# A change to a kernel

A Trainium2 kernel in raw Bass. Each change is traced through the code before it is run; then its result is given, and at the end why.

## The inputs

From the reference program:

~~~python
D_MODEL = 1024
BATCH = 1
SEQ = 1024
DEPTH = 1
CHUNK = 64
MIX_WIDTH = D_MODEL
ATTN_WIDTH = MIX_WIDTH // 2
SSM_WIDTH = MIX_WIDTH - ATTN_WIDTH
HEAD_DIM = 64
N_HEADS = ATTN_WIDTH // HEAD_DIM
Q_BLOCK = 128
SSM_GROUP = 16
N_SSM_GROUPS = SSM_WIDTH // SSM_GROUP
SSM_STATE = 64
DT_MIN = 1e-3
DT_MAX = 1e-1
IN_WIDTH = 3 * ATTN_WIDTH + N_HEADS + SSM_WIDTH
N_EXPERTS = 32
TOP_K = 4
D_FF = D_MODEL
SWIGLU_LIMIT = 7.0
SWIGLU_ALPHA = 1.702
MOE_BLOCK = 128
PLE_DIM = 256
NORM_EPS = 1e-5
kernel_name = "hymba_s5_fox_moe_ple_encoder"
~~~

The reference program's inputs, by name, type and shape:

~~~text
x: float32 [1, 1024, 1024]
p: float32 [1, 1, 1024, 256]
norm_mix_g: float32 [1, 1024]
w_in: float32 [1, 1024, 2056]
b_f: float32 [1, 8]
lam_re: float32 [1, 32, 64]
lam_im: float32 [1, 32, 64]
log_dt: float32 [1, 32]
b_re: float32 [1, 32, 64, 16]
b_im: float32 [1, 32, 64, 16]
c_re: float32 [1, 32, 16, 64]
c_im: float32 [1, 32, 16, 64]
d_skip: float32 [1, 512]
w_glu: float32 [1, 512, 512]
b_glu: float32 [1, 512]
attn_out_g: float32 [1, 512]
ssm_out_g: float32 [1, 512]
w_out: float32 [1, 1024, 1024]
norm_ffn_g: float32 [1, 1024]
w_router: float32 [1, 1024, 32]
b_router: float32 [1, 32]
w_gu: float32 [1, 32, 1024, 2048]
b_gu: float32 [1, 32, 2048]
w_dn: float32 [1, 32, 1024, 1024]
b_dn: float32 [1, 32, 1024]
norm_ple_g: float32 [1, 1024]
w_ple_gate: float32 [1, 1024, 1024]
w_ple_proj: float32 [1, 256, 1024]
norm_final_g: float32 [1024]
~~~

## The kernel

This version passes the check below. Parts that the changes do not touch are left out, as marked.

~~~python
from contextlib import ExitStack
import math
import numpy as np
import concourse.bass as bass
from concourse import mybir
ALU = mybir.AluOpType
ACT = mybir.ActivationFunctionType
F32 = mybir.dt.float32
BF16 = mybir.dt.bfloat16
I32 = mybir.dt.int32
U32 = mybir.dt.uint32
AX_X = mybir.AxisListType.X
P = 128
D = 1024
T = 1024
KT = D // P
HEADS, DH = 8, 64
QT = T // P
CH = 8
NCH = T // CH
SSW = 512
SC = 16
NG = SSW // SC
GP = NG // 2
NB = 4
GB = GP // NB
E = 32
TOPK = 4
W = 256
FT = 8
MAXPASS = E + T * TOPK // W
ROWS = T * TOPK
EPS = 1e-5
WIDTHS = (96, 128, 160, 192, 224, 256)
NEG = -1e30
O_GMIX, O_GFFN, O_GPLE, O_GATT, O_GSSM, O_BGLU = 0, 8, 16, 24, 28, 32
O_LR, O_LI, O_LDT = 36, 52, 68
O_BR, O_BI, O_CR, O_CI = 84, 340, 596, 852
N_SMALL = 1108
O_ID, O_TRI, O_IOTA, O_PIDX, O_MA, O_MB = 0, 128, 256, 288, 289, 417
N_CONST = 545
PROJ = ([("u", t) for t in range(8)] + [("v", t) for t in range(8)] + [("f", n) for n in range(2)]
        + [("k", m, n) for m in range(4) for n in range(2)] + [("q", m, n) for m in range(4) for n in range(2)])
PIECES = [(k, b) for b in range(NB) for k in ("prep", "state", "out")]
PIECE_AFTER = {}
# ... lines 46 to 51 left out
def causal_units(h):
    s1 = [("s1", h, i, c) for i in range(QT) for c in range((i * P) // 512 + 1)]
    s2 = [("s2", h, k, c) for k in range(QT) for c in range(2 if (QT - k) * P > 512 else 1)]
    return s1, s2
def build(nc, x_cm, x_tm, pT, small, consts, b_f, d_skipT, b_router, gfin, w_in, w_glu, w_out,
          w_router, w_gu, w_dn, b_exp, w_ple_gate, w_ple_proj, out, hs, ys):
    with ExitStack() as ctx:
        sem = {}
        def S(name):
            if name not in sem:
                sem[name] = ctx.enter_context(nc.semaphore(name))
            return sem[name]
        base = (nc.sbuf_base + 127) // 128 * 128
        R_Q = base
        R_H = R_Q + 32768
        R_K = R_H + 32768
        R_V = R_K + 32768
        R_PT = R_V + 16640
        R_U = R_PT + 18432
        R_S = R_U + 16384
        R_C = R_S + 48640
        cursor = [R_C]
        def at(name, shape, dt, offset):
            return nc.alloc_sbuf_tensor_at(name, shape, dt, offset=offset)
        def sb(name, shape, dt=F32):
            size = int(np.prod(shape[1:])) * (2 if dt == BF16 else 4)
            t = at(name, shape, dt, cursor[0])
            cursor[0] += (size + 31) // 32 * 32
            return t
        ps = ctx.enter_context(nc.psum_tensor("ps", [P, 8, 512], F32))
        cst = sb("cst", [P, O_MA])
        par = sb("par", [P, N_SMALL])
        ident = cst[:, O_ID:O_ID + P]
# ... lines 85 to 104 left out
        passrow = sb("passrow", [1, (MAXPASS + 1) * 4], I32)
# ... lines 106 to 125 left out
        vA = at("vA", [P, QT, HEADS, DH + 1], F32, R_V)
        pT_e = at("pT_e", [P, 36, P], F32, R_PT)
# ... lines 128 to 185 left out
        xg = at("xg", [P, 2, D], F32, o); o += 8192
        xT = at("xT", [P, KT, W], F32, o); o += 8192
        actT = at("actT", [P, FT, W], F32, o); o += 8192
        yb = at("yb", [P, 2, D], F32, o); o += 8192
        yT = at("yT", [P, 2, W], F32, o); o += 2048
# ... lines 191 to 211 left out
        units += s1 + s2
        for h in range(HEADS):
            if h + 1 < HEADS:
                a, b = causal_units(h + 1)
                units += a + b
        unit_no = {n: i for i, n in enumerate(units)}
        kind_no = {}
        for kind in ("s1", "s2"):
            for i, n in enumerate([x for x in units if x[0] == kind]):
                kind_no[n] = i
        N1 = N2 = 12
        def pt_off(k):
            return sum(QT - a for a in range(k))
        block = ctx.enter_context(nc.Block())
        @block.sync
        def _(sp):
            for k in range(KT):
                sp.dma_start(hT[:, k, :], x_cm[:, k, :]).then_inc(S(f"in_ld{k}"), 16)
            sp.dma_start(w_u[:, :, :], w_in[:, :, 1544:2056]).then_inc(S("wu_ld"), 16)
            sp.dma_start(w_v[:, :, :], w_in[:, :, 1024:1536]).then_inc(S("wv_ld"), 16)
            sp.dma_start(wf[:, :, :], w_in[:, :, 1536:1544]).then_inc(S("wf_ld"), 16)
# ... lines 233 to 235 left out
            def toeplitz(b):
                sp.wait_ge(S("kd_ready"), b + 1)
                for t in range(CH):
                    sp.dma_start(toep[SC * t:SC * t + SC, :, SC * t:P], ksb[:, :, 0:P - SC * t]).then_inc(S("tp_ld"), 16)
# ... lines 240 to 251 left out
            sp.dma_start(wglu[:, :, :], w_glu).then_inc(S("wglu_ld"), 16)
            sp.wait_ge(S("s2_mm"), N2 * HEADS)
            sp.dma_start(x1[:, :, :], x_tm).then_inc(S("x1_ld"), 16)
            sp.wait_ge(S("pv_mm"), 2 * HEADS)
            sp.dma_start(wout[:, :, :], w_out).then_inc(S("wout_ld"), 16)
            sp.wait_ge(S("gt_mm"), 8)
            sp.dma_start(wr[:, :, :], w_router).then_inc(S("wr_ld"), 16)
            sp.wait_ge(S("tab_ready"), 1)
            sp.dma_start(passrow[0:1, :], passtab[0:MAXPASS + 1, :]).then_inc(S("tab_ld"), 16)
            sp.wait_ge(S("tab_ld"), 16)
            npass = sp.value_load(passrow[0:1, 3:4], min_val=T * TOPK // W, max_val=MAXPASS)
            def wait_at(name, value):
                sp.wait_ge(S(name), value)
                sp.sem_inc(S("sp_passed"), 1)
            def table(b):
                e = sp.value_load(passrow[0:1, bass.ds(4 * b, 1)], min_val=0, max_val=E - 1)
                return e
            def gu_chunk(e, f):
                sp.dma_start(wg[:, f], w_gu[bass.ds(e, 1), f].rearrange("o p k g m -> (o p) k g m")).then_inc(S(f"in_ld{f}"), 16)
            def dn_chunk(e, d):
                sp.dma_start(wd[:, d], w_dn[bass.ds(e, 1), d].rearrange("o p k m -> (o p) k m")).then_inc(S(f"dn_ld{d}"), 16)
            def rows(b):
                r0 = sp.value_load(passrow[0:1, bass.ds(4 * b + 1, 1)], min_val=0, max_val=ROWS)
                n = sp.value_load(passrow[0:1, bass.ds(4 * b + 2, 1)], min_val=0, max_val=W)
                with sp.If(n > P):
                    sp.dma_start(xg[:, :, :], hs[bass.ds(r0, W), :].rearrange("(a p) d -> p a d", p=P)).then_inc(S("rows_ld"), 16)
                with sp.Else():
                    sp.dma_start(xg[:, 0, :], hs[bass.ds(r0, P), :]).then_inc(S("rows_ld"), 16)
            sp.wait_ge(S("rt_mm"), 8)
            sp.wait_ge(S("rt_evac"), 8)
            e0 = table(0)
            for f in range(FT):
                gu_chunk(e0, f)
            for d in range(KT):
                dn_chunk(e0, d)
            sp.wait_ge(S("sc_ld"), 16 * (8 * TOPK + 1))
            sp.wait_ge(S("cleared"), 9)
            rows(0)
            sp.wait_ge(S("xp_mm"), 4)
            rows(1)
            with sp.Fori(1, npass) as b:
                e = table(b)
                for f in range(FT):
                    wait_at("gu_mm", b * FT - FT + f + 1)
                    gu_chunk(e, f)
                for d in range(KT):
                    wait_at("dn_mm", b * KT - KT + d + 1)
                    if d == 0:
                        wait_at("xp_mm", 4 * b + 4)
                        rows(b + 1)
                    dn_chunk(e, d)
            wait_at("gu_mm", npass * FT)
            sp.dma_start(wpg[:, :, :], w_ple_gate).then_inc(S("wp_ld"), 16)
            sp.dma_start(wpp[:, :, :], w_ple_proj).then_inc(S("wp_ld"), 16)
            sp.dma_start(ppT[:, :, :, :], pT).then_inc(S("wp_ld"), 16)
            sp.dma_start(gf[:, :], gfin).then_inc(S("wp_ld"), 16)
            for t in range(8):
                sp.wait_ge(S("o_ready"), t + 1)
# ... lines 310 to 313 left out
        def _(pool):
            g = nc.gpsimd
            chain = [0]
            def link(ins):
                chain[0] += 1
                ins.then_inc(S("pool_chain"), 1)
                pool.wait_ge(S("pool_chain"), chain[0])
            pool.dma_start(par[:, :], small).then_inc(S("small_ld"), 16)
            pool.dma_start(cst[:, :], consts[:, 0:O_MA]).then_inc(S("small_ld"), 16)
            pool.dma_start(masks[:, :], consts[:, O_MA:N_CONST]).then_inc(S("small_ld"), 16)
# ... lines 324 to 338 left out
            def bc(a, n):
                return a.unsqueeze(2).to_broadcast([P, GB, n, SC])
            def bt(a, n):
                return a.unsqueeze(3).to_broadcast([P, GB, n, SC])
# ... lines 343 to 394 left out
            pool.wait_ge(S("slots_ready"), 1)
            pool.dma_start(hs[ROWS:ROWS + W, :].rearrange("(p a) d -> p a d", a=2), hn[:, 0:2, :]).then_inc(S("sc_ld"), 16)
            for t in range(8):
                for k in range(TOPK):
                    g.indirect_dma_start(hs[:, :], bass.IndirectOffsetOnAxis(ap=slots[:, t * TOPK + k:t * TOPK + k + 1], axis=0),
                                         hn[:, t, :], None).then_inc(S("sc_ld"), 16)
            pool.wait_ge(S("tab_ld"), 16)
            pool.wait_ge(S("sc_ld"), 16 * (8 * TOPK + 1))
            npass = pool.value_load(passrow[0:1, 3:4], min_val=T * TOPK // W, max_val=MAXPASS)
            e0 = pool.value_load(passrow[0:1, 0:1], min_val=0, max_val=E - 1)
            pool.dma_start(bin_[:, :], b_exp[bass.ds(e0, 1)].rearrange("o p c -> (o p) c")).then_inc(S("be_ld"), 16)
            pool.sem_inc(S("y_free"), 1)
            def wait_at(name, value):
                pool.wait_ge(S(name), value)
                pool.sem_inc(S("pool_passed"), 1)
            with pool.Fori(0, npass) as b:
                e = pool.value_load(passrow[0:1, bass.ds(4 * b + 4, 1)], min_val=0, max_val=E - 1)
                r0 = pool.value_load(passrow[0:1, bass.ds(4 * b + 1, 1)], min_val=0, max_val=ROWS)
                n = pool.value_load(passrow[0:1, bass.ds(4 * b + 2, 1)], min_val=0, max_val=W)
                wait_at("be_used", b + 1)
                pool.dma_start(bin_[:, :], b_exp[bass.ds(e, 1)].rearrange("o p c -> (o p) c")).then_inc(S("be_ld"), 16)
                wait_at("y_evac", b * KT + KT + 2)
                with pool.If(n > P):
                    pool.dma_start(ys[bass.ds(r0, W), :].rearrange("(a p) d -> p a d", p=P), yb[:, :, :]).then_inc(S("y_st"), 16)
                with pool.Else():
                    pool.dma_start(ys[bass.ds(r0, P), :], yb[:, 0, :]).then_inc(S("y_st"), 16)
                pool.wait_ge(S("y_st"), b * 16 + 16)
                pool.sem_inc(S("y_free"), 1)
            wait_at("be_ld", npass * 16 + 16)
            for t in range(8):
                if t >= 2:
                    pool.wait_ge(S("yg_used"), t - 1)
                for k in range(TOPK):
                    g.indirect_dma_start(yg[:, t % 2, k, :], None, ys[0:ROWS, :],
                                         bass.IndirectOffsetOnAxis(ap=slots[:, t * TOPK + k:t * TOPK + k + 1], axis=0)
                                         ).then_inc(S(f"yg_ld{t % 2}"), 16)
        @block.scalar
        def _(act):
# ... lines 433 to 440 left out
            act.wait_ge(S("small_ld"), 96)
            a.activation(cf[:, 0, :], par[:, O_LDT:O_LDT + GP], ACT.Exp).then_inc(S("dt_ready"), 1)
            act.wait_ge(S("ang_ready"), 1)
            a.activation(cf[:, 2, :], cf[:, 1, :], ACT.Exp)
# ... lines 445 to 447 left out
            def piece(kind, b):
                if kind == "prep":
                    act.wait_ge(S("ut_mm"), b + 1)
                    a.activation(ugT[:, :, :], ps[:, 0:2, :].rearrange("p b (s j) -> p (b s) j", j=NCH), ACT.Copy).then_inc(S("ut_evac"), 1)
                    act.wait_ge(S("bt_mm"), b + 1)
                    a.activation(bm_r[:, :, :], ps[:, 6, :].rearrange("p (s j) -> p s j", j=P), ACT.Copy)
                    a.activation(bm_i[:, :, :], ps[:, 7, :].rearrange("p (s j) -> p s j", j=P), ACT.Copy).then_inc(S("bt_evac"), 1)
                    act.wait_ge(S("kk_mm"), b + 1)
                    a.activation(ksb[:, :, :].rearrange("p (g s) j -> p s g j", s=2), ps[0:SC, 0:2, :].rearrange("p s (g j) -> p s g j", j=NCH), ACT.Copy).then_inc(S("k_evac"), 1)
                if kind == "out":
                    act.wait_ge(S("sy_mm"), b + 1)
# ... lines 459 to 462 left out
            for i, un in enumerate(PROJ):
# ... lines 464 to 466 left out
                if un[0] == "u":
                    a.activation(u[:, :, un[1], :], ps[:, bank, :].rearrange("p (g c) -> p g c", c=SC), ACT.Copy).then_inc(S("pj_evac"), 1)
                elif un[0] == "v":
                    a.activation(vA[:, un[1], :, 0:DH], ps[:, bank, :].rearrange("p (h d) -> p h d", d=DH), ACT.Copy).then_inc(S("pj_evac"), 1)
                elif un[0] == "f":
                    if un[1] == 1:
                        act.wait_ge(S("lf_in"), 1)
                        a.activation(azf[:, :], azf[:, :], ACT.Exp, scale=-1.0).then_inc(S("act_chain"), 1)
                        act.wait_ge(S("act_chain"), 1)
                        a.activation(azf[:, :], azf[:, :], ACT.Ln, bias=1.0).then_inc(S("lf_out"), 1)
# ... lines 477 to 491 left out
            def exps(h):
                for un in causal_units(h)[1]:
                    n = kind_no[un]
                    _, _, k, c = un
                    q0, q1 = k * P + 512 * c, min(T, k * P + 512 * c + 512)
                    act.wait_ge(S("s2_mm"), n + 1)
                    dst = pT_e[:, pt_off(k) + 4 * c:pt_off(k) + 4 * c + (q1 - q0) // P, :].rearrange("p b q -> p (b q)")
                    a.activation(dst, ps[:, unit_no[un] % 4, 0:q1 - q0], ACT.Exp).then_inc(S("exp_done"), 1)
            for h in range(HEADS):
                exps(h)
                if h == 3:
                    act.wait_ge(S("gel_in"), 1)
                    a.activation(gel[:, :, :, :].rearrange("p g t c -> p (g t c)"), gel[:, :, :, :].rearrange("p g t c -> p (g t c)"), ACT.Tanh, scale=math.sqrt(2 / math.pi)).then_inc(S("gel_th"), 1)
            for t in range(8):
                act.wait_ge(S("gt_mm"), t + 1)
                a.activation(gT[:, :, t * P:t * P + P], ps[:, t % 4, :].rearrange("p (c j) -> p c j", c=4), ACT.Copy).then_inc(S("gt_evac"), 1)
            for n in range(8):
                co, hf = n // 2, n % 2
                act.wait_ge(S("gl_mm"), n + 1)
                a.activation(sgl[:, n % 2, :], ps[:, 4 + n % 2, :], ACT.Sigmoid, bias=par[:, O_BGLU + co:O_BGLU + co + 1]).then_inc(S("gl_sig"), 1)
                act.wait_ge(S("gl_out"), n + 1)
                a.activation(sqs[:, co, hf * 512:hf * 512 + 512], osg[:, n % 2, :], ACT.Square)
                a.activation(ssmT[:, co, hf * 512:hf * 512 + 512], osg[:, n % 2, :], ACT.Copy,
                             scale=par[:, O_GSSM + co:O_GSSM + co + 1]).then_inc(S("ssm_ready"), 1)
            act.wait_ge(S("pv_evac"), 2 * HEADS)
            for i in range(QT):
                a.activation(attnT[:, i // 2, 512 * (i % 2):512 * (i % 2) + 512], attn[:, i, :], ACT.Square, accum_out=ssum[:, i:i + 1]).then_inc(S("as_ready"), 1)
# ... lines 519 to 528 left out
            def ffn_norm(t):
                act.wait_ge(S("x1_ready"), t + 1)
                a.activation(hn[:, t, :], x1[:, t, :], ACT.Square, accum_out=ssum[:, t:t + 1]).then_inc(S("fs_ready"), 1)
                act.wait_ge(S("fm_ready"), t + 1)
                a.activation(ssum[:, t:t + 1], ssum[:, t:t + 1], ACT.Sqrt).then_inc(S("fd_ready"), 1)
            def router_in(t):
                act.wait_ge(S("ht_mm"), t + 1)
                for k in range(KT):
                    ins = a.activation(h2T[:, t % 2, k, :], ps[:, 4 + k // 4, (k % 4) * P:(k % 4) * P + P], ACT.Copy,
                                       scale=par[:, O_GFFN + k:O_GFFN + k + 1])
                ins.then_inc(S("ht_evac"), 1)
            for t in range(8):
                ffn_norm(t)
                router_in(t)
            act.wait_ge(S("top_ready"), 1)
            a.activation(ex4[:, :, :], ex4[:, :, :], ACT.Exp).then_inc(S("ge_ready"), 1)
            act.wait_ge(S("tab_ld"), 16)
            npass = act.value_load(passrow[0:1, 3:4], min_val=T * TOPK // W, max_val=MAXPASS)
            def xt_evac(j, count):
                act.wait_ge(S("xp_mm"), count)
                for q in range(2):
                    k = 2 * j + q
                    ins = a.activation(xT[:, k, :], ps[:, 6 + j % 2, q * W:q * W + W], ACT.Copy,
                                       scale=par[:, O_GFFN + k:O_GFFN + k + 1])
                ins.then_inc(S("xt_evac"), 1)
            act.wait_ge(S("sc_ld"), 16 * (8 * TOPK + 1))
            for j in range(4):
                xt_evac(j, j + 1)
            act.sem_inc(S("y_evac"), 2)
            with act.Fori(0, npass) as b:
                for f in range(FT):
                    act.wait_ge(S("g_ready"), b * FT + f + 1)
                    a.activation(sg[:, f % 2, :], gb[:, f % 2, :], ACT.Sigmoid, scale=1.702).then_inc(S("sig_ready"), 1)
                for j in range(4):
                    xt_evac(j, b * 4 + 4 + j + 1)
                act.wait_ge(S("y_free"), b + 1)
                for d in range(KT):
                    act.wait_ge(S("yt_mm"), b * KT + d + 3)
                    a.activation(yb[:, :, d * P:d * P + P], ps[:, 4 + d % 2, 0:W].rearrange("p (a d) -> p a d", a=2),
                                 ACT.Copy).then_inc(S("y_evac"), 1)
            def ple_norm(t):
                act.wait_ge(S("x2_ready"), t + 1)
                a.activation(sqj[:, :], x1[:, t, :], ACT.Square, accum_out=ssum[:, t:t + 1]).then_inc(S("ps_ready"), 1)
                act.wait_ge(S("pm_ready"), t + 1)
                a.activation(ssum[:, t:t + 1], ssum[:, t:t + 1], ACT.Sqrt).then_inc(S("pd_ready"), 1)
            def ple_in(t):
                act.wait_ge(S("nt_mm"), t + 1)
                for k in range(KT):
                    ins = a.activation(xnT[:, t % 2, k, :], ps[:, k // 4, (k % 4) * P:(k % 4) * P + P], ACT.Copy,
                                       scale=par[:, O_GPLE + k:O_GPLE + k + 1])
                ins.then_inc(S("nt_evac"), 1)
            def ple_gate(t, n):
                act.wait_ge(S("pg_mm"), 2 * t + n + 1)
                if t:
                    act.wait_ge(S("x3_half"), 2 * t + n - 1)
                a.activation(sgp[:, n * 512:n * 512 + 512], ps[:, 2 + n, :], ACT.Sigmoid).then_inc(S("pg_sig"), 1)
            def fin_norm(t):
                act.wait_ge(S("x3_half"), 2 * t + 2)
                a.activation(sqj[:, :], x1[:, t, :], ACT.Square, accum_out=rstd[:, t:t + 1]).then_inc(S("zs_ready"), 1)
                act.wait_ge(S("zm_ready"), t + 1)
                a.activation(rstd[:, t:t + 1], rstd[:, t:t + 1], ACT.Sqrt).then_inc(S("zd_ready"), 1)
# ... lines 590 to 600 left out
        def _(dve):
            v = nc.vector
            chain = [0]
            def link(ins):
                chain[0] += 1
                ins.then_inc(S("dve_chain"), 1)
                dve.wait_ge(S("dve_chain"), chain[0])
# ... lines 608 to 615 left out
            C = lambda i: cf[:, i, :]
# ... lines 617 to 638 left out
            def cmul(o_r, o_i, a_r, a_i, b_r, b_i, x, y):
                v.tensor_tensor(x, a_r, b_r, ALU.mult)
                link(v.tensor_tensor(y, a_i, b_i, ALU.mult))
                link(v.tensor_tensor(o_r, x, y, ALU.subtract))
                v.tensor_tensor(x, a_r, b_i, ALU.mult)
                link(v.tensor_tensor(y, a_i, b_r, ALU.mult))
                link(v.tensor_tensor(o_i, x, y, ALU.add))
# ... lines 646 to 779 left out
            def row_max(h):
                for un in causal_units(h)[0]:
                    _, _, i, c = un
                    w = min(512, (i + 1) * P - 512 * c)
                    dve.wait_ge(S("s1_mm"), kind_no[un] + 1)
                    dst = mx[:, h % 2, i:i + 1] if i < 4 else mx2[:, i - 4, c:c + 1]
                    v.tensor_reduce(dst, ps[:, unit_no[un] % 4, 0:w], AX_X, ALU.max).then_inc(S("rm_done"), 1)
                dve.wait_ge(S("rm_done"), N1 * (h + 1))
                v.tensor_tensor(mx[:, h % 2, 4:8], mx2[:, :, 0], mx2[:, :, 1], ALU.max).then_inc(S("mx_ready"), 1)
            def neg_row(h):
                dve.wait_ge(S("mt_mm"), h + 1)
                v.tensor_scalar(mrow[:, h % 2, :], ps[0:8, 6, 0:P], -1.0, None, ALU.mult).then_inc(S("mr_ready"), 1)
            def head_out(h, half):
                dve.wait_ge(S("pv_mm"), 2 * h + half + 1)
                acc = ps[:, 4 + half, 0:4 * (DH + 1)].rearrange("p (i d) -> p i d", d=DH + 1)
                if h:
                    dve.wait_ge(S("pv_evac"), 2 * h - 1 + half)
                link(v.reciprocal(rden[:, half, :], acc[:, :, DH]))
                v.tensor_tensor(attn[:, 4 * half:4 * half + 4, DH * h:DH * h + DH], acc[:, :, 0:DH],
                                rden[:, half, :].unsqueeze(2).to_broadcast([P, 4, DH]), ALU.mult).then_inc(S("pv_evac"), 1)
            row_max(0)
            neg_row(0)
            for h in range(HEADS):
                if h + 1 < HEADS:
                    row_max(h + 1)
                head_out(h, 0)
                if h + 1 < HEADS:
                    neg_row(h + 1)
                head_out(h, 1)
# ... lines 809 to 824 left out
            def resid(t, n):
                w = 2 * t + n
                dve.wait_ge(S("wo_mm"), w + 1)
                xx = x1[:, t, n * 512:n * 512 + 512]
                link(v.scalar_tensor_tensor(xx, ps[:, 2 * (w % 2) + 1, :], rss[:, t:t + 1], xx, ALU.mult, ALU.add))
                v.tensor_tensor(xx, ps[:, 2 * (w % 2), :], xx, ALU.add).then_inc(S("wo_evac"), 1)
            def norm_rows(t):
                dve.wait_ge(S("wo_evac"), 2 * t + 2)
                v.nop().then_inc(S("x1_ready"), 1)
                dve.wait_ge(S("fs_ready"), t + 1)
                v.tensor_scalar(ssum[:, t:t + 1], ssum[:, t:t + 1], 1.0 / D, EPS, ALU.mult, ALU.add).then_inc(S("fm_ready"), 1)
                dve.wait_ge(S("fd_ready"), t + 1)
                link(v.reciprocal(rstd[:, t:t + 1], ssum[:, t:t + 1]))
                v.tensor_scalar(hn[:, t, :], x1[:, t, :], rstd[:, t:t + 1], None, ALU.mult).then_inc(S("hn_ready"), 1)
            def logits(t):
                dve.wait_ge(S("rt_mm"), t + 1)
                link(v.tensor_tensor(lg[:, t, :], ps[:, 6 + t % 2, 0:32], brt[:, :], ALU.add))
                link(v.max(m8[:, t, :], lg[:, t, :]))
                v.max_index(i8[:, t, :], m8[:, t, :], lg[:, t, :]).then_inc(S("rt_evac"), 1)
# ... lines 844 to 854 left out
            link(v.tensor_tensor(ex4[:, :, :], m8[:, :, 0:TOPK], m8[:, :, 0:1].to_broadcast([P, 8, TOPK]), ALU.subtract))
            v.tensor_copy(idxf[:, :].rearrange("p (t k) -> p t k", k=TOPK), i8[:, :, 0:TOPK]).then_inc(S("top_ready"), 1)
            dve.wait_ge(S("top_ready"), 1)
            ohf = oh[:, :, :, :].rearrange("p t k e -> p (t k) e")
# ... lines 859 to 866 left out
            R = lambda i: rt[:, i, :]
# ... lines 868 to 891 left out
            v.tensor_tensor(R(8), R(8), R(5), ALU.mult)
            link(v.tensor_tensor(R(9), iota32, R(5), ALU.mult))
            v.tensor_reduce(tabf[:, 0:1], R(9), AX_X, ALU.add)
            v.tensor_reduce(tabf[:, 1:2], R(7), AX_X, ALU.add)
            link(v.tensor_reduce(tabf[:, 2:3], R(8), AX_X, ALU.add))
            v.tensor_scalar(tabf[:, 2:3], tabf[:, 2:3], float(W), None, ALU.min)
            link(v.tensor_copy(tabf[:, 3:4], R(3)[:, 31:32]))
            v.tensor_copy(passtab[:, :], tabf[:, :]).then_inc(S("tab_ready"), 1)
            dve.wait_ge(S("tab_ld"), 16)
            dve.wait_ge(S("sc_ld"), 16 * (8 * TOPK + 1))
            npass = dve.value_load(passrow[0:1, 3:4], min_val=T * TOPK // W, max_val=MAXPASS)
            v.memset(xg[:, 1, :], 0.0).then_inc(S("cleared"), 1)
            for i in range(8):
                v.memset(ps[:, i, :], 0.0).then_inc(S("cleared"), 1)
            dve.sem_inc(S("gu_evac"), 2)
            dve.sem_inc(S("yt_evac"), 2)
            with dve.Fori(0, npass) as b:
                dve.wait_ge(S("be_ld"), b * 16 + 16)
                dve.wait_ge(S("yt_evac"), b * KT + 2)
                v.tensor_copy(bcur[:, 0:24], bin_[:, :])
                v.tensor_scalar(bcur[:, 24:32], bin_[:, 8:16], 1.0, None, ALU.add).then_inc(S("be_used"), 1)
                dve.wait_ge(S("be_used"), b + 1)
                def glu_out(f):
                    dve.wait_ge(S("sig_ready"), b * FT + f + 1)
                    v.tensor_tensor(tb[:, f % 2, :], gb[:, f % 2, :], sg[:, f % 2, :], ALU.mult).then_inc(S("tb_ready"), 1)
                    dve.wait_ge(S("tb_ready"), b * FT + f + 1)
                    v.scalar_tensor_tensor(actT[:, f, :], ub[:, f % 2, :], -6.0, tb[:, f % 2, :],
                                           ALU.max, ALU.mult).then_inc(S("act_ready"), 1)
                for f in range(FT):
                    dve.wait_ge(S("gu_mm"), b * FT + f + 1)
                    if f >= 2:
                        dve.wait_ge(S("act_ready"), b * FT + f - 1)
                    v.tensor_scalar(gb[:, f % 2, :], ps[:, f % 2, 0:W], bcur[:, f:f + 1], 7.0, ALU.add, ALU.min).then_inc(S("g_ready"), 1)
                    v.tensor_scalar(ub[:, f % 2, :], ps[:, f % 2, W:2 * W], bcur[:, 24 + f:25 + f], 8.0, ALU.add, ALU.min).then_inc(S("gu_evac"), 1)
                    if f >= 1:
                        glu_out(f - 1)
                dve.wait_ge(S("gu_evac"), b * FT + FT + 2)
                glu_out(FT - 1)
                for d in range(KT):
                    dve.wait_ge(S("dn_mm"), b * KT + d + 1)
                    dve.wait_ge(S("yt_mm"), b * KT + d + 1)
                    v.tensor_scalar(yT[:, d % 2, :], ps[:, 2 + d % 2, 0:W], bcur[:, 16 + d:17 + d], None, ALU.add).then_inc(S("yt_evac"), 1)
            def combine(t):
                dve.wait_ge(S(f"yg_ld{t % 2}"), 16 * TOPK * (t // 2 + 1))
                for k in range(TOPK):
                    ins = v.scalar_tensor_tensor(x1[:, t, :], yg[:, t % 2, k, :], gates[:, t, k:k + 1], x1[:, t, :], ALU.mult, ALU.add)
# ... lines 938 to 940 left out
                dve.wait_ge(S("x2_ready"), t + 1)
                v.nop().then_inc(S("yg_used"), 1)
                dve.wait_ge(S("ps_ready"), t + 1)
                v.tensor_scalar(ssum[:, t:t + 1], ssum[:, t:t + 1], 1.0 / D, EPS, ALU.mult, ALU.add).then_inc(S("pm_ready"), 1)
# ... lines 945 to 969 left out
        def _(pe):
# ... lines 971 to 1051 left out
            def bank_free(un):
                n = unit_no[un]
                if n >= 4:
                    old = units[n - 4]
                    pe.wait_ge(S("rm_done" if old[0] == "s1" else "exp_done"), kind_no[old] + 1)
                return ps[:, n % 4, :]
            def scores_rows(h):
                for un in causal_units(h)[0]:
                    _, _, i, c = un
                    w = min(512, (i + 1) * P - 512 * c)
                    o_ = bank_free(un)
                    diag = (i * P) // 512 == c
                    ins = m.matmul(o_[:, 0:w], qA[0:66, h, i * P:i * P + P], kA[0:66, h, 512 * c:512 * c + w], start=True, stop=not diag)
                    if diag:
                        ins = m.matmul(o_[:, w - P:w], ident_b[:, :], mask_qk[:, :], start=False, stop=True)
                    ins.then_inc(S("s1_mm"), 1)
            def scores_cols(h):
                pe.wait_ge(S("mr_ld"), 16 * (h + 1))
                for un in causal_units(h)[1]:
                    _, _, k, c = un
                    q0, q1 = k * P + 512 * c, min(T, k * P + 512 * c + 512)
                    o_ = bank_free(un)
                    ins = m.matmul(o_[:, 0:q1 - q0], kA[0:67, h, k * P:k * P + P], qA[0:67, h, q0:q1], start=True, stop=(c != 0))
                    if c == 0:
                        ins = m.matmul(o_[:, 0:P], ident_b[:, :], mask_kq[:, :], start=False, stop=True)
                    ins.then_inc(S("s2_mm"), 1)
            def values(h, half):
                pe.wait_ge(S("exp_done"), N2 * (h + 1))
                if h:
                    pe.wait_ge(S("pv_evac"), 2 * h - 1 + half)
                for i in range(4 * half, 4 * half + 4):
                    for k in range(i + 1):
                        ins = m.matmul(ps[:, 4 + half, (i % 4) * (DH + 1):(i % 4 + 1) * (DH + 1)], pT_e[:, pt_off(k) + i - k, :],
                                       vA[:, k, h, :], start=(k == 0), stop=(k == i))
                ins.then_inc(S("pv_mm"), 1)
            def turn_max(h):
                pe.wait_ge(S("mx_ready"), h + 1)
                if h:
                    pe.wait_ge(S("mr_ready"), h)
                m.transpose(ps[0:8, 6, 0:P], mx[:, h % 2, :], ident).then_inc(S("mt_mm"), 1)
            pe.wait_ge(S("pj_evac"), len(PROJ))
            pe.wait_ge(S("sy_evac"), NB)
            pe.wait_ge(S("aug_q"), 1)
# ... lines 1095 to 1099 left out
            scores_cols(0)
            for h in range(HEADS):
                if h + 1 < HEADS:
                    scores_rows(h + 1)
# ... lines 1104 to 1109 left out
            pe.wait_ge(S("gel_out"), 1)
            pe.wait_ge(S("exp_done"), N2 * HEADS)
            for t in range(8):
                if t >= 4:
# ... lines 1114 to 1118 left out
            pe.wait_ge(S("wglu_ld"), 16)
            pe.wait_ge(S("pv_evac"), 2 * HEADS)
            for n in range(8):
                co, hf = n // 2, n % 2
# ... lines 1123 to 1140 left out
            def project(t, n):
                w = 2 * t + n
                if w >= 2:
                    pe.wait_ge(S("wo_evac"), w - 1)
                for k in range(4):
                    m.matmul(ps[:, 2 * (w % 2), :], attnT[:, k, t:T:CH], wout[:, k, n * 512:n * 512 + 512], start=(k == 0), stop=(k == 3))
                for k in range(4):
                    ins = m.matmul(ps[:, 2 * (w % 2) + 1, :], ssmT[:, k, t * P:t * P + P], wout[:, 4 + k, n * 512:n * 512 + 512],
                                   start=(k == 0), stop=(k == 3))
                ins.then_inc(S("wo_mm"), 1)
            def turn_rows(t):
                pe.wait_ge(S("hn_ready"), t + 1)
                if t:
                    pe.wait_ge(S("ht_evac"), t)
                for k in range(KT):
                    ins = m.transpose(ps[:, 4 + k // 4, (k % 4) * P:(k % 4) * P + P], hn[:, t, k * P:k * P + P], ident)
                ins.then_inc(S("ht_mm"), 1)
            def route(t):
                pe.wait_ge(S("ht_evac"), t + 1)
                if t >= 2:
                    pe.wait_ge(S("rt_evac"), t - 1)
                for k in range(KT):
                    ins = m.matmul(ps[:, 6 + t % 2, 0:32], h2T[:, t % 2, k, :], wr[:, k, :], start=(k == 0), stop=(k == KT - 1))
                ins.then_inc(S("rt_mm"), 1)
# ... lines 1165 to 1175 left out
                    project(t + 1, 1)
                route(t)
            pe.wait_ge(S("sel_ready"), 1)
            pe.wait_ge(S("wo_evac"), 16)
            sf = sel[:, :, :].rearrange("p t e -> p (t e)")
            m.matmul(ps[:, 0, 0:256], tri, sf, start=True, stop=True)
            m.matmul(ps[:, 0, 256:512], ones[:, :], sf, start=True, stop=True).then_inc(S("cnt_mm"), 1)
            pe.wait_ge(S("tab_ld"), 16)
            npass = pe.value_load(passrow[0:1, 3:4], min_val=T * TOPK // W, max_val=MAXPASS)
            pe.wait_ge(S("cleared"), 9)
            def turn_x(j):
                for q in range(2):
                    k = 2 * j + q
                    for a_ in range(2):
                        ins = m.transpose(ps[:, 6 + j % 2, q * W + a_ * P:q * W + a_ * P + P], xg[:, a_, k * P:k * P + P], ident)
                ins.then_inc(S("xp_mm"), 1)
            pe.wait_ge(S("rows_ld"), 16)
            for j in range(4):
                if j >= 2:
                    pe.wait_ge(S("xt_evac"), j - 1)
                turn_x(j)
            pe.sem_inc(S("yt_mm"), 2)
            def by_width(n, body):
                def level(i):
                    if i == len(WIDTHS) - 1:
                        body(WIDTHS[i])
                        return
                    with pe.If(n <= WIDTHS[i]):
                        body(WIDTHS[i])
                    with pe.Else():
                        level(i + 1)
                        pe.nop()
                level(0)
            with pe.Fori(0, npass) as b:
                n = pe.value_load(passrow[0:1, bass.ds(4 * b + 2, 1)], min_val=0, max_val=W)
                pe.wait_ge(S("xt_evac"), b * 4 + 4)
                def gate_up(w):
                    for f in range(FT):
                        pe.wait_ge(S(f"in_ld{f}"), b * 16 + 32)
                        pe.wait_ge(S("gu_evac"), b * FT + f + 1)
                        for g_ in range(2):
                            for k in range(KT):
                                ins = m.matmul(ps[:, f % 2, g_ * W:g_ * W + w], wg[:, f, k, g_, :], xT[:, k, 0:w], start=(k == 0), stop=(k == KT - 1))
                        ins.then_inc(S("gu_mm"), 1)
                by_width(n, gate_up)
                pe.wait_ge(S("rows_ld"), b * 16 + 32)
                for j in range(4):
                    pe.wait_ge(S("xt_evac"), b * 4 + j + 3)
                    turn_x(j)
                def turn_y(d):
                    pe.wait_ge(S("yt_evac"), b * KT + d + 3)
                    pe.wait_ge(S("y_evac"), b * KT + d + 1)
                    for a_ in range(2):
                        ins = m.transpose(ps[:, 4 + d % 2, a_ * P:a_ * P + P], yT[:, d % 2, a_ * P:a_ * P + P], ident)
                    ins.then_inc(S("yt_mm"), 1)
                def down(w):
                    for d in range(KT):
                        pe.wait_ge(S(f"dn_ld{d}"), b * 16 + 16)
                        pe.wait_ge(S("yt_evac"), b * KT + d + 1)
                        for f in range(FT):
                            if d == 0:
                                pe.wait_ge(S("act_ready"), b * FT + f + 1)
                            ins = m.matmul(ps[:, 2 + d % 2, 0:w], wd[:, d, f, :], actT[:, f, 0:w], start=(f == 0), stop=(f == FT - 1))
                        ins.then_inc(S("dn_mm"), 1)
                        if d >= 1:
                            turn_y(d - 1)
                by_width(n, down)
                turn_y(KT - 1)
            def turn_tail(t):
                pe.wait_ge(S("xn_ready"), t + 1)
                if t:
                    pe.wait_ge(S("nt_evac"), t)
                for k in range(KT):
                    ins = m.transpose(ps[:, k // 4, (k % 4) * P:(k % 4) * P + P], xn[:, k * P:k * P + P], ident)
                ins.then_inc(S("nt_mm"), 1)
            def ple(t, n):
                if n == 0:
                    pe.wait_ge(S("nt_evac"), t + 1)
                if t:
                    pe.wait_ge(S("x3_half"), 2 * t + n - 1)
                s = slice(n * 512, n * 512 + 512)
                for k in range(2):
                    m.matmul(ps[:, 4 + n, :], ppT[:, k, t, :], wpp[:, k, s], start=(k == 0), stop=(k == 1))
                for k in range(KT):
                    ins = m.matmul(ps[:, 2 + n, :], xnT[:, t % 2, k, :], wpg[:, k, s], start=(k == 0), stop=(k == KT - 1))
                ins.then_inc(S("pg_mm"), 1)
            pe.wait_ge(S("wp_ld"), 64)
            pe.wait_ge(S("y_evac"), npass * KT + 2)
            turn_tail(0)
            for t in range(8):
                ple(t, 0)
                if t + 1 < 8:
                    turn_tail(t + 1)
                ple(t, 1)
_SHAPE_CONSTS = None
def shape_constants():
    c = np.zeros((P, N_CONST), np.float32)
    i = np.arange(P)
    c[:, O_ID:O_ID + P] = np.eye(P, dtype=np.float32)
    c[:, O_TRI:O_TRI + P] = (i[:, None] < i[None, :])
    c[:, O_MA:O_MA + P] = np.where(i[None, :] <= i[:, None], 0.0, NEG)
    c[:, O_MB:O_MB + P] = np.where(i[:, None] <= i[None, :], 0.0, NEG)
    c[:, O_IOTA:O_IOTA + 32] = np.arange(32)
    c[:, O_PIDX] = i
    return c
def kernel(x, p, norm_mix_g, w_in, b_f, lam_re, lam_im, log_dt, b_re, b_im, c_re, c_im, d_skip, w_glu, b_glu,
# ... lines 1282 to 1285 left out
    A = np.asarray
    cont = np.ascontiguousarray
    def col(a):
        return A(a).reshape(-1, P).T
    def kmaj(a):
        a = A(a)
        return cont(a.reshape(-1, P, a.shape[-1]).transpose(1, 0, 2))
    def pairs(a):
        a = A(a)
        a = a.reshape((GP, 2, 64) + a.shape[2:])
        return np.moveaxis(a, 0, 2).reshape(P, -1)
# ... lines 1297 to 1306 left out
    ins = {
        "x_cm": kmaj(x2.T), "x_tm": x2.reshape(P, 8, D), "pT": ple, "small": small, "consts": shape_constants(),
        "b_f": A(b_f).reshape(8, 1), "d_skipT": A(d_skip).reshape(NG, SC).T,
        "b_router": np.broadcast_to(A(b_router).reshape(1, E), (P, E)),
        "gfin": np.broadcast_to(A(norm_final_g).reshape(1, D), (P, D)),
        "w_in": kmaj(w_in[0]), "w_glu": kmaj(w_glu[0]), "w_out": kmaj(w_out[0]), "w_router": kmaj(w_router[0]),
# ... lines 1313 to 1317 left out
    for name, a in ins.items():
        arrays[f"in_{name}"] = cont(a)
        aps.append(nc.dram_tensor(f"in_{name}", a.shape, mybir.dt.from_np(a.dtype), kind="ExternalInput").ap())
    out = nc.dram_tensor("out", (P, 8, D), F32, kind="ExternalOutput").ap()
    hs = nc.dram_tensor("sorted_rows", (ROWS + W, D), F32).ap()
    ys = nc.dram_tensor("expert_rows", (ROWS + W, D), F32).ap()
# ... lines 1324 to 1327 left out
~~~

## The check

Each version is built for the chip and then run in the instruction-level simulator with its race detector on. The run must end, and the outputs must be finite and agree with the reference within bounds. A version can fail by a data race, a semaphore race, a deadlock, NaN or inf, wrong values, a read of memory that it has not written, or a refusal by the build. The simulator fills memory that was never written with NaN and refuses most reads of bytes that still belong to an earlier tile.

## Change 1, to the kernel above

~~~diff
--- before.py
+++ after.py
@@ -31,7 +31,7 @@
 MAXPASS = E + T * TOPK // W
 ROWS = T * TOPK
 EPS = 1e-5
-WIDTHS = (96, 128, 160, 192, 224, 256)
+WIDTHS = tuple(range(P, W + 1, 16))
 NEG = -1e30
 O_GMIX, O_GFFN, O_GPLE, O_GATT, O_GSSM, O_BGLU = 0, 8, 16, 24, 28, 32
 O_LR, O_LI, O_LDT = 36, 52, 68
@@ -220,6 +220,8 @@
             for i, n in enumerate([x for x in units if x[0] == kind]):
                 kind_no[n] = i
         N1 = N2 = 12
+        def v_at(h):
+            return min(h * (DH + 1), HEADS * (DH + 1) - P)
         def pt_off(k):
             return sum(QT - a for a in range(k))
         block = ctx.enter_context(nc.Block())
@@ -280,13 +282,13 @@
             sp.wait_ge(S("rt_mm"), 8)
             sp.wait_ge(S("rt_evac"), 8)
             e0 = table(0)
-            for f in range(FT):
+            gu_chunk(e0, 0)
+            sp.wait_ge(S("sc_ld"), 16 * (8 * TOPK + 1))
+            rows(0)
+            for f in range(1, FT):
                 gu_chunk(e0, f)
             for d in range(KT):
                 dn_chunk(e0, d)
-            sp.wait_ge(S("sc_ld"), 16 * (8 * TOPK + 1))
-            sp.wait_ge(S("cleared"), 9)
-            rows(0)
             sp.wait_ge(S("xp_mm"), 4)
             rows(1)
             with sp.Fori(1, npass) as b:
@@ -413,7 +415,7 @@
                 n = pool.value_load(passrow[0:1, bass.ds(4 * b + 2, 1)], min_val=0, max_val=W)
                 wait_at("be_used", b + 1)
                 pool.dma_start(bin_[:, :], b_exp[bass.ds(e, 1)].rearrange("o p c -> (o p) c")).then_inc(S("be_ld"), 16)
-                wait_at("y_evac", b * KT + KT + 2)
+                wait_at("y_evac", b * KT + KT + 3)
                 with pool.If(n > P):
                     pool.dma_start(ys[bass.ds(r0, W), :].rearrange("(a p) d -> p a d", p=P), yb[:, :, :]).then_inc(S("y_st"), 16)
                 with pool.Else():
@@ -544,28 +546,40 @@
             a.activation(ex4[:, :, :], ex4[:, :, :], ACT.Exp).then_inc(S("ge_ready"), 1)
             act.wait_ge(S("tab_ld"), 16)
             npass = act.value_load(passrow[0:1, 3:4], min_val=T * TOPK // W, max_val=MAXPASS)
-            def xt_evac(j, count):
-                act.wait_ge(S("xp_mm"), count)
-                for q in range(2):
-                    k = 2 * j + q
-                    ins = a.activation(xT[:, k, :], ps[:, 6 + j % 2, q * W:q * W + W], ACT.Copy,
-                                       scale=par[:, O_GFFN + k:O_GFFN + k + 1])
-                ins.then_inc(S("xt_evac"), 1)
+            def xt_half(a_, count):
+                for j in range(2):
+                    act.wait_ge(S("xp_mm"), count + j + 1)
+                    for q in range(4):
+                        k = 4 * j + q
+                        ins = a.activation(xT[:, k, a_ * P:a_ * P + P], ps[:, 6 + j, q * P:q * P + P], ACT.Copy,
+                                           scale=par[:, O_GFFN + k:O_GFFN + k + 1])
+                    ins.then_inc(S("xt_evac"), 1)
+            def xt_rows(n, count):
+                xt_half(0, count)
+                with act.If(n > P):
+                    xt_half(1, count + 2)
+                with act.Else():
+                    act.wait_ge(S("xp_mm"), count + 4)
+                    act.sem_inc(S("xt_evac"), 2)
+            def y_out(d, count):
+                act.wait_ge(S("yt_mm"), count)
+                a.activation(yb[:, :, d * P:d * P + P], ps[:, 4 + d % 2, 0:W].rearrange("p (a d) -> p a d", a=2),
+                             ACT.Copy).then_inc(S("y_evac"), 1)
+            xt_rows(act.value_load(passrow[0:1, 2:3], min_val=0, max_val=W), 0)
+            act.sem_inc(S("y_evac"), 2)
             act.wait_ge(S("sc_ld"), 16 * (8 * TOPK + 1))
-            for j in range(4):
-                xt_evac(j, j + 1)
-            act.sem_inc(S("y_evac"), 2)
             with act.Fori(0, npass) as b:
+                n_next = act.value_load(passrow[0:1, bass.ds(4 * b + 6, 1)], min_val=0, max_val=W)
                 for f in range(FT):
                     act.wait_ge(S("g_ready"), b * FT + f + 1)
                     a.activation(sg[:, f % 2, :], gb[:, f % 2, :], ACT.Sigmoid, scale=1.702).then_inc(S("sig_ready"), 1)
-                for j in range(4):
-                    xt_evac(j, b * 4 + 4 + j + 1)
+                    if f == 0:
+                        y_out(KT - 1, b * KT + 2)
+                xt_rows(n_next, b * 4 + 4)
                 act.wait_ge(S("y_free"), b + 1)
-                for d in range(KT):
-                    act.wait_ge(S("yt_mm"), b * KT + d + 3)
-                    a.activation(yb[:, :, d * P:d * P + P], ps[:, 4 + d % 2, 0:W].rearrange("p (a d) -> p a d", a=2),
-                                 ACT.Copy).then_inc(S("y_evac"), 1)
+                for d in range(KT - 1):
+                    y_out(d, b * KT + d + 3)
+            y_out(KT - 1, npass * KT + 2)
             def ple_norm(t):
                 act.wait_ge(S("x2_ready"), t + 1)
                 a.activation(sqj[:, :], x1[:, t, :], ACT.Square, accum_out=ssum[:, t:t + 1]).then_inc(S("ps_ready"), 1)
@@ -791,7 +805,8 @@
                 v.tensor_scalar(mrow[:, h % 2, :], ps[0:8, 6, 0:P], -1.0, None, ALU.mult).then_inc(S("mr_ready"), 1)
             def head_out(h, half):
                 dve.wait_ge(S("pv_mm"), 2 * h + half + 1)
-                acc = ps[:, 4 + half, 0:4 * (DH + 1)].rearrange("p (i d) -> p i d", d=DH + 1)
+                own = h * (DH + 1) - v_at(h)
+                acc = ps[:, 4 + half, :].rearrange("p (i d) -> p i d", d=P)[:, :, own:own + DH + 1]
                 if h:
                     dve.wait_ge(S("pv_evac"), 2 * h - 1 + half)
                 link(v.reciprocal(rden[:, half, :], acc[:, :, DH]))
@@ -898,11 +913,11 @@
             link(v.tensor_copy(tabf[:, 3:4], R(3)[:, 31:32]))
             v.tensor_copy(passtab[:, :], tabf[:, :]).then_inc(S("tab_ready"), 1)
             dve.wait_ge(S("tab_ld"), 16)
-            dve.wait_ge(S("sc_ld"), 16 * (8 * TOPK + 1))
             npass = dve.value_load(passrow[0:1, 3:4], min_val=T * TOPK // W, max_val=MAXPASS)
-            v.memset(xg[:, 1, :], 0.0).then_inc(S("cleared"), 1)
             for i in range(8):
                 v.memset(ps[:, i, :], 0.0).then_inc(S("cleared"), 1)
+            dve.wait_ge(S("sc_ld"), 16 * (8 * TOPK + 1))
+            v.memset(yT[:, 1, :], 0.0).then_inc(S("cleared"), 1)
             dve.sem_inc(S("gu_evac"), 2)
             dve.sem_inc(S("yt_evac"), 2)
             with dve.Fori(0, npass) as b:
@@ -1081,8 +1096,9 @@
                     pe.wait_ge(S("pv_evac"), 2 * h - 1 + half)
                 for i in range(4 * half, 4 * half + 4):
                     for k in range(i + 1):
-                        ins = m.matmul(ps[:, 4 + half, (i % 4) * (DH + 1):(i % 4 + 1) * (DH + 1)], pT_e[:, pt_off(k) + i - k, :],
-                                       vA[:, k, h, :], start=(k == 0), stop=(k == i))
+                        ins = m.matmul(ps[:, 4 + half, (i % 4) * P:(i % 4 + 1) * P], pT_e[:, pt_off(k) + i - k, :],
+                                       vA[:, k, :, :].rearrange("p h d -> p (h d)")[:, v_at(h):v_at(h) + P],
+                                       start=(k == 0), stop=(k == i))
                 ins.then_inc(S("pv_mm"), 1)
             def turn_max(h):
                 pe.wait_ge(S("mx_ready"), h + 1)
@@ -1182,32 +1198,47 @@
             m.matmul(ps[:, 0, 256:512], ones[:, :], sf, start=True, stop=True).then_inc(S("cnt_mm"), 1)
             pe.wait_ge(S("tab_ld"), 16)
             npass = pe.value_load(passrow[0:1, 3:4], min_val=T * TOPK // W, max_val=MAXPASS)
+            pe.wait_ge(S("cleared"), 8)
+            def turn_half(a_, count):
+                for j in range(2):
+                    if type(count) is not int or count + j >= 2:
+                        pe.wait_ge(S("xt_evac"), count + j - 1)
+                    for q in range(4):
+                        k = 4 * j + q
+                        ins = m.transpose(ps[:, 6 + j, q * P:q * P + P], xg[:, a_, k * P:k * P + P], ident)
+                    ins.then_inc(S("xp_mm"), 1)
+            def turn_rows_in(n, count):
+                turn_half(0, count)
+                with pe.If(n > P):
+                    turn_half(1, count + 2)
+                with pe.Else():
+                    pe.sem_inc(S("xp_mm"), 2)
+            pe.wait_ge(S("rows_ld"), 16)
+            turn_rows_in(pe.value_load(passrow[0:1, 2:3], min_val=0, max_val=W), 0)
             pe.wait_ge(S("cleared"), 9)
-            def turn_x(j):
-                for q in range(2):
-                    k = 2 * j + q
-                    for a_ in range(2):
-                        ins = m.transpose(ps[:, 6 + j % 2, q * W + a_ * P:q * W + a_ * P + P], xg[:, a_, k * P:k * P + P], ident)
-                ins.then_inc(S("xp_mm"), 1)
-            pe.wait_ge(S("rows_ld"), 16)
-            for j in range(4):
-                if j >= 2:
-                    pe.wait_ge(S("xt_evac"), j - 1)
-                turn_x(j)
-            pe.sem_inc(S("yt_mm"), 2)
+            pe.sem_inc(S("yt_mm"), 1)
             def by_width(n, body):
-                def level(i):
-                    if i == len(WIDTHS) - 1:
-                        body(WIDTHS[i])
+                def level(lo, hi):
+                    if lo + 1 == hi:
+                        body(WIDTHS[lo])
                         return
-                    with pe.If(n <= WIDTHS[i]):
-                        body(WIDTHS[i])
+                    mid = (lo + hi) // 2
+                    with pe.If(n <= WIDTHS[mid - 1]):
+                        level(lo, mid)
+                        pe.nop()
                     with pe.Else():
-                        level(i + 1)
+                        level(mid, hi)
                         pe.nop()
-                level(0)
+                level(0, len(WIDTHS))
+            def turn_y(d, halves, ready, free):
+                pe.wait_ge(S("yt_evac"), ready)
+                pe.wait_ge(S("y_evac"), free)
+                for a_ in range(halves):
+                    ins = m.transpose(ps[:, 4 + d % 2, a_ * P:a_ * P + P], yT[:, d % 2, a_ * P:a_ * P + P], ident)
+                ins.then_inc(S("yt_mm"), 1)
             with pe.Fori(0, npass) as b:
                 n = pe.value_load(passrow[0:1, bass.ds(4 * b + 2, 1)], min_val=0, max_val=W)
+                n_next = pe.value_load(passrow[0:1, bass.ds(4 * b + 6, 1)], min_val=0, max_val=W)
                 pe.wait_ge(S("xt_evac"), b * 4 + 4)
                 def gate_up(w):
                     for f in range(FT):
@@ -1217,17 +1248,11 @@
                             for k in range(KT):
                                 ins = m.matmul(ps[:, f % 2, g_ * W:g_ * W + w], wg[:, f, k, g_, :], xT[:, k, 0:w], start=(k == 0), stop=(k == KT - 1))
                         ins.then_inc(S("gu_mm"), 1)
+                        if f == 0:
+                            turn_y(KT - 1, 2, b * KT + 2, b * KT + 1)
                 by_width(n, gate_up)
                 pe.wait_ge(S("rows_ld"), b * 16 + 32)
-                for j in range(4):
-                    pe.wait_ge(S("xt_evac"), b * 4 + j + 3)
-                    turn_x(j)
-                def turn_y(d):
-                    pe.wait_ge(S("yt_evac"), b * KT + d + 3)
-                    pe.wait_ge(S("y_evac"), b * KT + d + 1)
-                    for a_ in range(2):
-                        ins = m.transpose(ps[:, 4 + d % 2, a_ * P:a_ * P + P], yT[:, d % 2, a_ * P:a_ * P + P], ident)
-                    ins.then_inc(S("yt_mm"), 1)
+                turn_rows_in(n_next, b * 4 + 4)
                 def down(w):
                     for d in range(KT):
                         pe.wait_ge(S(f"dn_ld{d}"), b * 16 + 16)
@@ -1238,9 +1263,9 @@
                             ins = m.matmul(ps[:, 2 + d % 2, 0:w], wd[:, d, f, :], actT[:, f, 0:w], start=(f == 0), stop=(f == FT - 1))
                         ins.then_inc(S("dn_mm"), 1)
                         if d >= 1:
-                            turn_y(d - 1)
+                            turn_y(d - 1, 1 if w <= P else 2, b * KT + d + 2, b * KT + d + 1)
                 by_width(n, down)
-                turn_y(KT - 1)
+            turn_y(KT - 1, 2, npass * KT + 2, npass * KT + 1)
             def turn_tail(t):
                 pe.wait_ge(S("xn_ready"), t + 1)
                 if t:
@@ -1260,7 +1285,7 @@
                     ins = m.matmul(ps[:, 2 + n, :], xnT[:, t % 2, k, :], wpg[:, k, s], start=(k == 0), stop=(k == KT - 1))
                 ins.then_inc(S("pg_mm"), 1)
             pe.wait_ge(S("wp_ld"), 64)
-            pe.wait_ge(S("y_evac"), npass * KT + 2)
+            pe.wait_ge(S("y_evac"), npass * KT + 3)
             turn_tail(0)
             for t in range(8):
                 ple(t, 0)
~~~

### Trace

1. Hunks in order.
- `WIDTHS` becomes 128, 144, ..., 256 (9 values).
- New helper `v_at(h)`.
- SP: `rows(0)` moves between `gu_chunk(e0, 0)` and the other chunks; the wait `cleared` 9 is dropped; `xg`, `rows_ld`, `sc_ld`.
- Pool: the `y_evac` wait goes from +2 to +3; `yb`, `ys`.
- ACT: `xt_half`/`xt_rows` with an If on n; `y_out`; chunk 7 is deferred to the next trip; `xT`, banks 4 to 7, `xp_mm`, `xt_evac`, `yt_mm`, `y_evac`.
- DVE `head_out`: new view of banks 4, 5.
- DVE: the `ps` memsets move ahead of the `sc_ld` wait; memset of `xg[:, 1]` replaced by `yT[:, 1]`.
- PE `values`: 128-wide outputs, `vA` window at `v_at(h)`.
- PE: `turn_half`, `turn_rows_in` with `pe.sem_inc(S("xp_mm"), 2)`, seed of `yt_mm` 1, binary `by_width`, `turn_y` with explicit counts, final `y_evac` wait +3.

2. Attention window. `v_at(h)` = min(65h, 392). h=0: 0, own 0; h=6: 390, own 0; h=7: 392, own 455−392 = 63, so columns 63:128 are read and `vA` columns 392:520 end at the row's end. Four outputs of 128 fill one bank of 512. Groups i run one after another, so each `start=(k == 0)` clears bits of finished groups only; the Trainium skill, PSUM page, says the data stays. The waits on `pv_mm` and `pv_evac` are unchanged. This part holds.

3. Dropped `cleared` wait on SP. DVE no longer writes `xg`. `rows(0)` still follows `sp.wait_ge(S("sc_ld"), 16 * (8 * TOPK + 1))`. `xg[:, 1]` is read only under `pe.If(n > P)`, the same condition that loads it. `xT[:, k, 0:w]` reaches past 128 only if n > 128, since n ≤ 128 selects w = 128 (`WIDTHS[0]`). No unwritten read arises. What earlier tensors share the bytes at `o` is in lines left out.

4. PSUM memsets before `sc_ld`. They follow `tab_ld`, hence `tab_ready`. The DVE read of the `cnt_mm` result in bank 0 is in lines left out. PE waits `cleared` 8 before its first transpose into bank 6; 8 is reached by the eight bank memsets, 9 by the `yT` memset, and PE waits 9 before the loop. `turn_y(KT - 1, 2, ...)` of trip 0 reads `yT[:, 1]`, which that memset wrote.

5. `yt_mm` count. Seed 1. Trip b: one increment at f == 0, seven in `down`: value 8b+2 after the deferred turn, 8b+d+3 after `turn_y(d)`. ACT waits `b * KT + 2` and `b * KT + d + 3`: trip 0 gives 2, then 3..9; trip 1 gives 10. Final turn gives 8·npass+2, matching `y_out(KT - 1, npass * KT + 2)`. DVE writing `yT[:, d % 2]` waits 8b+d+1: d=1 needs 8b+2, the deferred turn that read `yT[:, 1]`; d=2 needs 8b+3, turn 0. Consistent.

6. `y_evac` count. Seed 2; the deferred copy gives 8b+3, chunk d gives 8b+d+4, ending at 8b+10. Pool trip b waits 8b+11 = 8(b+1)+3, the deferred copy of chunk 7 in trip b+1; the last trip gets it from the `y_out` after the loop. `turn_y(d - 1, ..., free = 8b+d+1)`: chunk 0 into bank 4 needs 8b+2, chunk 6 of the previous trip; chunk 1 into bank 5 needs 8b+3, the deferred copy; the deferred turn needs 8b+1, chunk 5 of the previous trip, bank 5. All match.

7. Overwrite of `yb` chunk 7 against the store. The deferred copy in trip b comes before `act.wait_ge(S("y_free"), b + 1)`. The last store that read chunk 7 is store b−2; ACT waited `y_free` ≥ b in trip b−1, which Pool raises after store b−2 completed. Store b−1 waits for this very copy. Chunks 0..6 of trip b wait `y_free` b+1, after store b−1. Cycle test: Pool trip b−1 waits for ACT trip b, f == 0, which needs `g_ready` from DVE trip b, which needs `be_ld` 16b+16; that DMA is issued before the `y_evac` wait in Pool trip b−1. No cycle. The seed `act.sem_inc(S("y_evac"), 2)` precedes all copies.

8. `turn_half` bank reuse. Pre-loop count 0: j=0,1 no wait; half 1 waits `xt_evac` 1, 2. Trip b, count 4b+4: waits 4b+3, 4b+4, already met by the trip's first wait 4b+4. Half 1 waits 4b+5, 4b+6, the evacuations of banks 6 and 7. The If arm is sound.

9. The Else arm of `turn_rows_in`, taken when n ≤ 128. Mean load per expert is 4096/32 = 128, so such passes occur; also the table row read at b+1 = npass (index 4·47+6 = 194 < 196, in bounds). Sequence on PE: four transposes into bank 6 with `then_inc(xp_mm, 1)`, four into bank 7 with `then_inc(xp_mm, 1)`, then `pe.sem_inc(S("xp_mm"), 2)` with no wait between. Does the bare increment wait for the transposes? The Trainium skill, PSUM page, states that semaphore operations run on the sequencer, which waits only for dispatch of earlier instructions, so such an increment can fire while a matmul is in flight. Take count 8 (trip 1): `xp_mm` is 8; the +2 may land before either transpose group completes, giving 10. ACT's `act.wait_ge(S("xp_mm"), count + j + 1)` waits 9 and 10. Value 9 or 10 can be met by the transposes' increments or by the sequencer's +2. In the second case ACT reads banks 6 and 7 while PE writes them. SP's `wait_at("xp_mm", 4 * b + 4)` needs all increments and stays safe. Nothing orders the +2 after the two +1s: a wait that different increments can meet.

10. The Else arm of `xt_rows`. `act.wait_ge(S("xp_mm"), count + 4)` orders against PE only; `act.sem_inc(S("xt_evac"), 2)` follows eight copies still possibly in flight. With count 8, `xt_evac` can go 8 → 10 before the copies' increments. PE's next waits are 12 (`b * 4 + 4`), which needs every increment, then 11 and 12 already passed. Thresholds 9 and 10 are awaited only in the If arm. This one is unordered among increments but no intermediate wait uses it.

11. Other bare increments. `pe.sem_inc(S("yt_mm"), 1)` and the DVE seeds precede any engine increment of those semaphores. `dve.sem_inc(S("yt_evac"), 2)` may pass the `yT` memset, but PE's `cleared` 9 wait covers that read.

12. `by_width`. Range (0,9) splits at 4: n ≤ 176; (0,4) at 2: n ≤ 144; (0,2): n ≤ 128. Each leaf has w ≥ n. With `halves` 1, ACT still copies 0:256 of bank 4 or 5, memset or previously written; Pool stores `yb[:, 0, :]` only. Values hold.

13. Weighing. Counts, indices and liveness close in steps 2 to 8 and 12. The open fault is step 9: at the first pass with n ≤ 128, `xp_mm` receives a sequencer +2 unordered with the two transpose increments that ACT's waits at count+1 and count+2 rely on. The ambiguity exists on every schedule; the PSUM read-write clash on banks 6, 7 is its possible consequence. The forecast is a semaphore race on `xp_mm`.

Verdict before the run: it fails with a semaphore race (chance of passing: 12 in 100).

### Result

The version failed with a semaphore race.

~~~text
SemaphoreRace: Activation (I-2086) waits for semaphore $144 xp_mm >= 5, which can be met by PE (I-7367) (incremented it to 5) and also by PE (I-7388) (incremented it to 8): on hardware the wait may pass after either.
~~~

## Trying a fix

Step 9 found this fault. `Activation` waits for `xp_mm` >= 5, `count + j + 1` at count 4, j 0; PE I-7367 is the first transpose group's increment to 5, I-7388 the `Else` arm's +2 to 8. Step 10's `xt_evac` +2 has the same form and gets the same guard.

~~~diff
--- before.py
+++ after.py
@@ -561,4 +561,5 @@
                 with act.Else():
                     act.wait_ge(S("xp_mm"), count + 4)
+                    act.wait_ge(S("xt_evac"), count + 2)
                     act.sem_inc(S("xt_evac"), 2)
             def y_out(d, count):
@@ -1213,4 +1214,5 @@
                     turn_half(1, count + 2)
                 with pe.Else():
+                    pe.wait_ge(S("xp_mm"), count + 2)
                     pe.sem_inc(S("xp_mm"), 2)
             pe.wait_ge(S("rows_ld"), 16)
~~~

Each +2 now follows completion of the two increments before it, so count+1 and count+2 on `xp_mm` can be met only by transposes. All totals stay the same. Each new wait needs only increments its own engine has already issued, so no cycle arises. The remaining risk is a second fault hidden by the first, perhaps in the moved memsets, the deferred chunk 7 or left-out lines; the printed counts there close. Chance of passing: 85 in 100.

The patched version passed the check.

The pass confirms the `xp_mm` repair; the patched version was not run on a chip. The patch cures the fault. The PE guard gives up an overlap: in the Else arm PE no longer issues past the transposes until both groups have completed. The `xt_evac` guard adds order that no printed wait needs, as step 10 shows, and no run tested it alone.

## Why change 1 failed

The deciding rule is in the Trainium skill, PSUM page: semaphore operations run on the sequencer, which waits only for dispatch of earlier instructions. In the original kernel only transposes raised `xp_mm`, each increment attached to its own transpose. By that page a chip could give `PSUM_COLLISION` or wrong data if ACT is already waiting and its reads overlap the transposes (not run).

The trace in hindsight. Step 9 decided it, by the real cause. Its example used count 8; the message shows count 4, trip 0.

Step 10 named the unordered `act.sem_inc(S("xt_evac"), 2)` and closed it; the patched version guards it as well, so the run does not test that step's reasoning. Step 9 took passes with n ≤ 128 from the mean load of 128, an inference; the message supports one, since in the If arm the transposes that bring `xp_mm` to 8 wait for ACT's copies and so come only after ACT's wait at 5. Steps 3 and 4 rested on left-out lines (tensors sharing `xg`'s bytes, the read of bank 0 before the memsets). The patch touches neither place, so its pass settles them for the simulator, not for the chip.

To carry over. When a branch skips work and pads a semaphore with a bare `sem_inc`, check whether engine instructions just before it raise the same semaphore and whether any wait lies below the round's full total. Such a wait can pass on the padding while those instructions are still running, unless the padding is ordered after that wait or after the increments that it counts.
